# A change to a kernel

A Trainium2 kernel in raw Bass. Each change is traced through the code before it is run; then its result is given, and at the end why.

## The inputs

From the reference program:

~~~python
D_MODEL = 1024
BATCH = 1
SEQ = 256
DEPTH = 2
CTX_LEN = 256
GRID_W = 64
Q_BLOCK = 128
ROPE_BASE = 10000.0
NORM_EPS = 1e-6
MLA_HEADS = 8
MLA_NOPE = 64
MLA_ROPE = 32
MLA_V = 64
Q_LORA = 256
KV_LORA = 128
MLA_WIDTH = MLA_HEADS * MLA_V
CONV_CH = 512
CONV_WIDTH = 31
DIFF_HEADS = 4
DIFF_HD = 64
DIFF_WIDTH = DIFF_HEADS * 2 * DIFF_HD
N_BRANCH = 3
IN_SPLITS = (Q_LORA, KV_LORA, MLA_ROPE, 2 * CONV_CH, DIFF_WIDTH, DIFF_WIDTH, DIFF_WIDTH, N_BRANCH * D_MODEL)
IN_COLS = Q_LORA + KV_LORA + MLA_ROPE + 2 * CONV_CH + 3 * DIFF_WIDTH + N_BRANCH * D_MODEL
N_GROUPS = 4
EXPERTS_PER_GROUP = 8
N_EXPERTS = N_GROUPS * EXPERTS_PER_GROUP
TOP_K_IN_GROUP = 2
EXPERT_FF = 256
kernel_name = 'hybrid_mla_conformer_diffattn_hmoe_block'
~~~

The reference program's inputs, by name, type and shape:

~~~text
x: float32 [1, 256, 1024]
c: float32 [1, 1024]
ctx: float32 [1, 256, 1024]
c_ctx: float32 [1024]
w_ada: float32 [2, 1024, 6144]
b_ada: float32 [2, 6144]
norm1_g: float32 [2, 1024]
w_in: float32 [2, 1024, 6048]
q_norm_g: float32 [2, 256]
w_uq: float32 [2, 256, 768]
kv_norm_g: float32 [2, 128]
w_ukv: float32 [2, 128, 1024]
conv_w: float32 [2, 31, 512]
conv_b: float32 [2, 512]
conv_ln_g: float32 [2, 512]
conv_ln_b: float32 [2, 512]
lam_q1: float32 [2, 64]
lam_k1: float32 [2, 64]
lam_q2: float32 [2, 64]
lam_k2: float32 [2, 64]
diff_subln_g: float32 [2, 128]
w_o_mla: float32 [2, 512, 1024]
w_o_conv: float32 [2, 512, 1024]
w_o_diff: float32 [2, 512, 1024]
w_out: float32 [2, 1024, 1024]
norm2_g: float32 [2, 1024]
w_rg: float32 [2, 1024, 4]
b_rg: float32 [2, 4]
w_re: float32 [2, 1024, 32]
b_re: float32 [2, 32]
w_gate: float32 [2, 32, 1024, 256]
w_up: float32 [2, 32, 1024, 256]
w_down: float32 [2, 32, 256, 1024]
final_g: float32 [1024]
~~~

## The kernel

This version passes the check below. Parts that the changes do not touch are left out, as marked.

~~~python
import math
from contextlib import ExitStack
import numpy as np
import concourse.bass as bass
from concourse import mybir
D = 1024
KD = D // 128
SEQ, CTX = 256, 256
T = CTX + SEQ
DEPTH = 2
GRID_W = 64
ROPE_BASE = 10000.0
# ... lines 13 to 17 left out
NG, EG, FF = 4, 8, 256
NE = NG * EG
# ... lines 20 to 24 left out
NRING = 3
NADA = 12
OVER = 15
NBLK = 48
# ... lines 29 to 50 left out
def build(nc, a):
    f32, i32 = mybir.dt.float32, mybir.dt.int32
    ALU, ACT, AX = mybir.AluOpType, mybir.ActivationFunctionType, mybir.AxisListType
    MUL, ADD, SUB = ALU.mult, ALU.add, ALU.subtract
# ... lines 55 to 59 left out
    def grid(ap, n):
        return ap.rearrange("p (n m) -> p n m", n=n)
    with ctx:
        x = grid(sb("x", [128, KD * T])[:, :], KD)
        h = grid(sb("h", [128, KD * T])[:, :], KD)
        arena = sb("arena", [128, 20720])
# ... lines 66 to 79 left out
        P = grid(sb("P", [128, 4 * 512])[:, :], 4)
        PT = grid(sb("PT", [128, 2 * 512])[:, :], 2)
        con = sb("con", [128, NC])
        vec = grid(sb("vec", [128, 2 * NV])[:, :], 2)
        ones = sb("ones", [128, 128])
        fing = sb("fing", [128, KD])
        silc = sb("silc", [128, 2 * KD * 2])
        silz = sb("silz", [128, KD * 32])[:, :]
        ada = [grid(sb(f"ada{l}", [128, 96])[:, :], 48) for l in range(2)]
        mod = [grid(sb(f"mod{l}", [128, 3 * KD * 2])[:, :], 3 * KD) for l in range(2)]
        st = sb("st", [128, 64])
        am = sb("am", [128, 96])
# ... lines 92 to 97 stand in the diff
        yy = grid(arena[:, m0 + 2048:m0 + 4096], 2)
        stage = grid(arena[:, m0:m0 + 4096], 4)
        xgt = grid(arena[:, m0 + 4096:m0 + 5120], 2)
        gt = grid(arena[:, m0 + 5120:m0 + 5632], 2)
        hid = grid(arena[:, m0 + 5632:m0 + 6144], 2)
        hidt = grid(arena[:, m0 + 6144:m0 + 6400], 2)
        rt = sb("routing", [128, 1824])[:, :]
# ... lines 105 to 113 left out
        bigs = rtile(8 * 128)
        big = [grid(bigs[:, 128 * n_:128 * n_ + 128], 4) for n_ in range(8)]
        col = [rtile(4) for _ in range(10)]
# ... lines 117 to 119 left out
        icol = rtile(4, i32)
        sl = grid(rtile(8, i32), 2)
        tok = rtile(4, i32)
        meta = [rtile(16, i32) for _ in range(2)]
        idx = rtile(NBLK, i32)
        zero = rtile(NBLK, i32)
        PS = [ctx.enter_context(nc.psum_tensor(f"bank{i}", [128, 512], f32)) for i in range(8)]
        BANK = {"a": PS[0], "d": PS[1]}
        CAP = [T // 8, SEQ // 8]
        h2d = [nc.dram_tensor(f"h2_{l}", [8 * CAP[l], D], f32).ap() for l in range(2)]
        yd = [nc.dram_tensor(f"y_{l}", [CAP[l] * NBLK, D], f32).ap() for l in range(2)]
        td = [nc.dram_tensor(f"tok_{l}", [CAP[l] * NBLK, 1], i32).ap() for l in range(2)]
        full = {"a": sem("act_tile_full"), "d": sem("dve_tile_full")}
        empty = {"a": sem("act_tile_empty"), "d": sem("dve_tile_empty")}
# ... lines 134 to 144 left out
        dve_step, pool_step = sem("dve_step"), sem("pool_step")
        out_ready, out_stored = sem("out_ready"), sem("out_stored")
        NAMES = ["sq_ready", "stat_ready", "recip_ready", "modded", "shifted",
                 "conv_v", "conv_sq", "conv_scaled", "conv_act", "conv_out",
                 "rope_part", "rope_pool", "kr_ready", "pool_set", "scores", "scores_max", "exp_ready",
                 "probs_ready", "pt_full", "pt_ready", "pv_full", "attn_out", "merge_part", "yt_ready", "g1_ready", "out_part",
# ... lines 151 to 159 stand in the diff
            return P[:, 2 * (u % 2):2 * (u % 2) + 2, :]
        def attn_units(l):
            tiles = range(0 if l == 0 else 2, 4)
            seen = [CTX if t < CTX // 128 else T for t in range(4)]
            return ([(i, t, seen[t]) for i in range(HA) for t in tiles],
# ... lines 165 to 188 left out
        def wait_apart(eng, sm, value):
            eng.wait_ge(sm, value)
            eng.sem_inc(passed, 1)
# ... lines 192 to 195 left out
        def rcon_at(n):
            return rcon[:, RCON[n][0]:RCON[n][1]]
        ident = con_at("ident")
# ... lines 199 to 225 left out
        def _(pe):
            made = {}
            def begin(b, name):
                n = len(number[b]) + 1
                made["a"], made["d"] = int(b == "a"), int(b == "d")
                assert (name not in number[b])
                number[b][name] = n
                if n > 1:
                    pe.wait_ge(empty[b], n - 1)
                return BANK[b]
            def end(b, ins):
                ins.then_inc(full[b], 1)
# ... lines 238 to 241 left out
            def mm(out, w, rhs, start, stop):
                return nc.tensor.matmul(out, w, rhs, start=start, stop=stop)
# ... lines 244 to 255 left out
            def ada_finish(key):
                for n in ada_behind(key):
                    _, la, u = units[n]
                    ps = begin("d", ("adaT", la, u))
                    pe.wait_ge(empty["d"], number["d"][("ada", la, u)])
                    for m in range(4):
                        last = mm(ps[:, 2 * m:2 * m + 2], ada_tmp(n)[:, 128 * m:128 * m + 128],
# ... lines 263 to 267 left out
            def column_tile(b, name, w, q0, cols=128, kk=KD, src=None):
                ps = begin(b, name)
                for k in range(kk):
                    rhs = src[k][:, q0:T] if isinstance(src, list) else src[:, k, q0:T]
                    last = mm(ps[0:cols, 0:T - q0], w(k), rhs, k == 0, k == kk - 1)
                end(b, last)
            def row_stats(name, parts):
                ps = begin("a", name)
                for c, (src, t) in enumerate(parts):
                    for j, s_ in enumerate(src):
                        last = mm(ps[:, c:c + 1], s_[:, t * 128:t * 128 + 128], ones[:, 0:1],
                                  j == 0, j == len(src) - 1)
                end("a", last)
            def spread(name, cols, q0=0):
                ps = begin("d", name)
# ... lines 283 to 291 stand in the diff
            for n in ada_behind(None):
                ada_unit(units[n])
            ada_finish(None)
            for l in range(DEPTH):
# ... lines 296 to 304 stand in the diff
                                                      ("a", 256, 128, 0), ("d", 384, 32, 0))):
                    column_tile(b, ("lora", l, i), lambda k: w[:, k, c0:c0 + cols], qq, cols, KD, h)
# ... lines 307 to 326 left out
                    column_tile("ad"[i % 2], ("dq", l, i), lambda k: w[:, k, 128 * i:128 * i + 128], q0, 128, KD, h)
# ... lines 328 to 335 left out
                    column_tile("ad"[i % 2], ("uq", l, i), lambda k: wq[:, k, 96 * i:96 * i + 96], q0, 96, 2, lora)
# ... lines 337 to 339 left out
                    column_tile("ad"[i % 2], ("uk", l, i), lambda k: wkv[:, 128 * i:128 * i + 64], 0, 64, 1, lora[:, 2:3])
# ... lines 341 to 349 left out
                    column_tile("ad"[i % 2], ("dk", l, i), lambda k: w[:, k, 128 * i:128 * i + 128], 0, 128, KD, h)
# ... lines 351 to 491 left out
                pe.wait_ge(empty["d"], number["d"][("dnb", l, HD - 1)])
# ... lines 493 to 500 left out
                for c in range(KD):
                    if c % 4 == 0:
                        w = unit(("out", l, c // 4))[:, 0:4096].rearrange("p (k n m) -> p k n m", k=KD, n=4)
                    column_tile("ad"[c % 2], ("out", l, c), lambda k: w[:, k, c % 4, :], q0, 128, KD, yt)
                    if c % 4 == 0:
                        ada_finish(("mg5", l, 0) if c == 0 else ("out", l, 0))
                    if c % 4 == 3:
# ... lines 508 to 541 stand in the diff
                        last = nc.tensor.transpose(PS[2 + par][:, k * C:k * C + C], xg[0:C, par, k * 128:k * 128 + 128],
                                                   ident[0:C, 0:C])
                    last.then_inc(full_sem, 1)
                def up_products(par, slot, full_sem):
                    w = slot.rearrange("p (g k m) -> p g k m", g=2, k=KD)
                    for k in range(KD):
                        for g in range(2):
                            last = mm(PS[4 + par][64 * g:64 * g + C, 0:FF], xgt[:, par, k * C:k * C + C], w[:, g, k, :],
                                      k == 0, k == KD - 1)
                    last.then_inc(full_sem, 1)
                def hidden_turn(par, full_sem):
                    for k in range(2):
                        last = nc.tensor.transpose(PS[0][:, k * C:k * C + C], hid[0:C, par, k * 128:k * 128 + 128],
                                                   ident[0:C, 0:C])
                    last.then_inc(full_sem, 1)
                def down_products(par, slot, full_sem):
                    w = grid(slot, 2)
                    for k in range(2):
                        for n in range(2):
                            last = mm(PS[6 + par][64 * n:64 * n + C, :], hidt[:, par, k * C:k * C + C],
                                      w[:, k, n * 512:n * 512 + 512], k == 0, k == 1)
                    last.then_inc(full_sem, 1)
# ... lines 564 to 597 left out
                with pe.Fori(1, NE // 4 - 1) as i:
                    group(i, False, False)
                group(NE // 4 - 1, False, True)
                do_down(3, NE // 4 - 1)
# ... lines 602 to 631 stand in the diff
            own = [0]
            def f(out, in_, fn, **kw):
                return nc.scalar.activation(out, in_, fn, **kw)
            eps = small[:, 0:1]
            def take(key):
                act.wait_ge(full["a"], A[key])
            def give(ins):
                ins.then_inc(empty["a"], 1)
            def square(s, k, t0, seen):
                if k >= 4:
                    act.wait_ge(s["ssq"], seen + k - 3)
                f(sqt(k)[:, t0 * 128:T], x[:, k, t0 * 128:T], ACT.Square).then_inc(s["sq_ready"], 1)
            def root(key, c0, n, scale, psc=0, done=True):
# ... lines 645 to 661 stand in the diff
            act.wait_ge(lam_sums, 1)
            f(small[:, 5:9], small[:, 1:5], ACT.Exp).then_inc(lam_exps, 1)
            act.wait_ge(consts_set, 2)
            act.wait_ge(x_loaded, 16)
            for l in range(DEPTH):
                s = S[l]
                q0 = 0 if l == 0 else CTX
                qt0, NQ = q0 // 128, T - q0
                nt = 4 - qt0
                SEGS = BOTH if l == 0 else BOTH[1:]
                if l == 1:
# ... lines 673 to 681 stand in the diff
                    f(lora[:, i, t0:T], PS[0][:, 0:T - t0], ACT.Copy)
                    give(f(P[:, p, t0:T], PS[0][:, 0:T - t0], ACT.Square))
                    if i == 0:
                        act.wait_ge(empty["d"], Dn[("lora", l, 1)])
                        f(P[:, 1, q0:T], lora[:, 1, q0:T], ACT.Square)
                f(small[:, 15:16], small[:, 15:16], ACT.Copy).then_inc(s["stat_ready"], 1)
                for j in range(CT):
                    take(("gluG", l, j))
                    if j >= 2:
                        act.wait_ge(empty["d"], Dn[("gluA", l, j - 2)])
# ... lines 692 to 791 left out
                for i in range(HD):
                    f(P[:, i, q0:T], qd[:, i, q0:T], ACT.Square).then_inc(s["stat_ready"], 1)
                gate(2, 0)
                take(("dn", l))
                root(None, 32, HD * nt, 1.0 / (2 * DH))
                for c in range(1, KD):
                    gate(2, c)
# ... lines 799 to 807 stand in the diff
                    if c >= 4:
                        act.wait_ge(s["out_part"], c // 2 - 1)
                    for v, t0, t1 in SEGS:
                        ins = f(P[:, j, t0:t1], PS[0][:, t0 - q0:t1 - q0], ACT.Copy,
                                scale=mod[l][:, 2 * KD + c, v:v + 1])
                    give(ins)
# ... lines 814 to 831 stand in the diff
                    act.wait_ge(s["xgt_full"], i * 4 + j + 1)
                    if not (isinstance(i, int) and 4 * i + j < 2):
                        act.wait_ge(s["gu_full"], i * 4 + j - 1)
                    f(xgt[:, j % 2, 0:KD * C], PS[2 + j % 2][:, 0:KD * C], ACT.Copy).then_inc(s["xgt_ready"], 1)
                def gate_tanh(j, i):
# ... lines 837 to 839 left out
                    f(gt[0:C, j % 2, :], PS[4 + j % 2][0:C, 0:FF], ACT.Tanh, scale=0.5).then_inc(s["gtanh"], 1)
                def y_out(j, i):
                    p = j % 2
                    act.wait_ge(s["y_full"], i * 4 + j + 1)
                    if not (isinstance(i, int) and 4 * i + j < 2):
                        act.wait_ge(s[f"y_stored{p}"], i * 64 + 32 * (j // 2))
                    f(yy[0:64 + C, p, 0:512], PS[6 + p][0:64 + C, :], ACT.Copy).then_inc(s["y_act"], 1)
                    act.wait_ge(s["y_act"], i * 4 + j + 1)
                    for n in range(2):
                        act.dma_start(yrow[0:C, bass.ds(i * 4 + j, 1), n * 512:n * 512 + 512],
                                      yy[64 * n:64 * n + C, p:p + 1, 0:512]).then_inc(s[f"y_stored{p}"], 16)
# ... lines 851 to 859 left out
                with act.Fori(1, NE // 4 - 1) as i:
                    group(i, False, False)
                group(NE // 4 - 1, False, True)
                y_out(3, NE // 4 - 1)
# ... lines 864 to 887 stand in the diff
            own = [0]
            V = nc.vector
            def step(ins):
                own[0] += 1
                ins.then_inc(dve_step, 1)
                dve.wait_ge(dve_step, own[0])
            def stt(out, in0, sc, in1, op0=MUL, op1=MUL):
                return V.scalar_tensor_tensor(out, in0, sc, in1, op0=op0, op1=op1)
            def take(key):
                dve.wait_ge(full["d"], Dn[key])
            def give(ins):
                ins.then_inc(empty["d"], 1)
# ... lines 900 to 911 left out
            def scales(l, which):
                dve.wait_ge(empty["d"], max(Dn[("adaT", l, u)] for u in {0: (0, 1, 2, 3), 1: (8, 9), 2: (4, 5)}[which]))
                if which == 2:
                    V.tensor_scalar(mod[l][:, 16:24, :], ada[l][:, 16:24, :], 0.5, None, MUL).then_inc(S[l]["g1_ready"], 1)
                    dve.wait_ge(S[l]["g1_ready"], 1)
                    return
                c0 = (KD, 4 * KD)[which]
                g = vec_at(l, ("norm1_g", "norm2_g")[which]).unsqueeze(2).to_broadcast([128, KD, 2])
                step(stt(mod[l][:, which * KD:which * KD + KD, :], ada[l][:, c0:c0 + KD, :], 1.0, g, ADD, MUL))
# ... lines 921 to 936 stand in the diff
            step(V.memset(small[:, :], 0.0))
# ... lines 938 to 966 left out
            for l in range(DEPTH):
                s = S[l]
                q0 = 0 if l == 0 else CTX
                qt0, NQ = q0 // 128, T - q0
                nt = 4 - qt0
# ... lines 972 to 979 stand in the diff
                give(V.tensor_copy(lora[64:96, 3, :], PS[1][0:32, :]))
                ada_raw(("lora", l, 0))
                dve.wait_ge(s["pool_set"], 1)
                for j in range(CT):
# ... lines 984 to 986 left out
                    dve.wait_ge(empty["a"], A[("gluG", l, j)])
# ... lines 988 to 1025 left out
                def swapped_sin(dst, src, nth, wait):
                    dve.wait_ge(s["rope_pool"], wait) if wait else dve.wait_ge(full["a"], A[("loraS", l)])
                    for o_, i_ in ((0, 1), (1, 0), (2, 3), (3, 2)):
                        ins = V.tensor_tensor(dst[32 * o_:32 * o_ + 32], src[32 * i_:32 * i_ + 32, :, CTX:T],
# ... lines 1030 to 1083 left out
                def conv_norm(u):
                    if u == 2:
                        take(("lnMb", l))
                        for c in range(CT):
                            ins = V.tensor_tensor(cv[:, c, q0:T], cv[:, c, q0:T], PS[1][:, q0:T], op=SUB)
# ... lines 1089 to 1189 left out
                for c in range(1, KD, 2):
                    take(("out", l, c))
                    for v, t0, t1 in SEGS:
                        ins = stt(x[:, c, t0:t1], PS[1][:, t0 - q0:t1 - q0], mod[l][:, 2 * KD + c, v:v + 1],
                                  x[:, c, t0:t1], MUL, ADD)
                    give(ins)
                    if c % 4 == 3:
# ... lines 1197 to 1210 stand in the diff
                    return r.unsqueeze(1).to_broadcast([128, nt, n])
                def first_max(values, n, desc, top, tmp, hot, best):
# ... lines 1213 to 1223 left out
                for t in range(nt):
                    ins = V.tensor_tensor(B[0][:, t, :].rearrange("p (g e) -> p g e", g=NG),
# ... lines 1226 to 1231 left out
                V.tensor_tensor(col[4][:, 0:nt], col[3][:, 0:nt], col[2][:, 0:nt], op=SUB).then_inc(s["gexp_in"], 1)
                V.tensor_tensor(B[4], B[2], B[3], op=ADD).then_inc(s["mask_ready"], 1)
# ... lines 1234 to 1237 left out
                step(V.tensor_scalar(col[8][:, 0:nt], col[7][:, 0:nt], 0.5, None, MUL))
                step(V.tensor_tensor(col[9][:, 0:nt], col[8][:, 0:nt], col[5][:, 0:nt], op=MUL))
                C = NQ // 8
                half_up = 1.0 / (2 * C) - 0.5
# ... lines 1242 to 1248 stand in the diff
                dve.wait_ge(empty["d"], Dn[("rank", l)])
                for sh in (1, 2, 4, 8, 16):
                    step(V.tensor_copy(cum2[:, 0:sh], cum[:, 0:sh]))
                    step(V.tensor_tensor(cum2[:, sh:NE], cum[:, sh:NE], cum[:, 0:NE - sh], op=ADD))
# ... lines 1253 to 1264 left out
                for m in range(2):
                    step(V.tensor_tensor(B[7], B[1], B[2 + m], op=MUL))
                    step(V.reduce_sum(col[0][:, 0:nt], B[7], AX.X))
                    step(V.tensor_copy(sl[:, m, 0:nt], col[0][:, 0:nt]))
                step(V.tensor_tensor(cmp15, cum.unsqueeze(1).to_broadcast([128, OVER, NE]),
                                     rcon_at("nth").unsqueeze(2).to_broadcast([128, OVER, NE]), op=ALU.is_le))
# ... lines 1271 to 1276 stand in the diff
                    if not (isinstance(i, int) and 4 * i + j < 2):
                        dve.wait_ge(s["ht_full"], i * 4 + j - 1)
                    stt(hid[0:C, p, :], gt[0:C, p, :], 1.0, PS[4 + p][0:C, 0:FF], ADD, MUL).then_inc(hid_half, 1)
# ... lines 1280 to 1282 left out
                def hidden_copy(j, i):
                    p = j % 2
                    dve.wait_ge(s["ht_full"], i * 4 + j + 1)
                    if not (isinstance(i, int) and 4 * i + j < 2):
                        dve.wait_ge(s["y_full"], i * 4 + j - 1)
                    V.tensor_copy(hidt[:, p, 0:2 * C], PS[0][:, 0:2 * C]).then_inc(s["hidt_ready"], 1)
# ... lines 1289 to 1292 left out
                group(0)
                with dve.Fori(1, NE // 4) as i:
# ... lines 1295 to 1314 stand in the diff
                        for k in range(4):
                            xs = x[:, 4 * half + k, (qt0 + t) * 128:(qt0 + t) * 128 + 128]
                            ins = stt(xs, PS[1][:, k * 128:k * 128 + 128], ada[l][:, 5 * KD + 4 * half + k, v:v + 1],
# ... lines 1318 to 1327 stand in the diff
            A, Dn = number["a"], number["d"]
            own = [0]
            G = nc.gpsimd
            def step(ins):
                own[0] += 1
                ins.then_inc(pool_step, 1)
# ... lines 1334 to 1344 stand in the diff
            for l in range(DEPTH):
                pool.dma_start(td[l].rearrange("(r b) o -> r (b o)", b=NBLK), zero[0:CAP[l], :]).then_inc(zeroed, 16)
            for l in range(DEPTH):
                s = S[l]
                q0 = 0 if l == 0 else CTX
                qt0, NQ = q0 // 128, T - q0
                nt = 4 - qt0
                if l == 1:
                    pool.wait_ge(empty["d"], Dn[("mix", 0, 3, 1)])
                G.memset(arena[:, 16384:16384 + CT * 2 * UP], 0.0).then_inc(s["pool_set"], 1)
                add_squares(s, range(KD), 0, 0)
                pool.wait_ge(s["pool_set"], 1)
                if l == 0:
                    G.memset(arena[:, 0:D], 0.0).then_inc(pool_step, 1)
# ... lines 1359 to 1407 left out
                pool.wait_ge(s["h2_stored"], 16 * nt)
                def gather(j, i):
# ... lines 1410 to 1412 left out
                    G.tensor_copy(icol[0:C, p:p + 1], idx[0:C, bass.ds(i * 4 + j, 1)]).then_inc(s["icol_ready"], 1)
                    wait_apart(pool, s["icol_ready"], i * 4 + j + 1)
                    pool.indirect_dma_start(out=xg[0:C, p, :], out_offset=None, in_=h2d[l][:, :],
                                            in_offset=bass.IndirectOffsetOnAxis(ap=icol[0:C, p:p + 1], axis=0)) \
# ... lines 1417 to 1419 left out
                with pool.Fori(1, NE // 4) as i:
                    for j in range(4):
                        gather(j, i)
# ... lines 1423 to 1444 stand in the diff
        @block.sync
        def _(sp):
            Dn = number["d"]
            sp.dma_start(silc[:, 16:32], a["cvec"]).then_inc(loaded, 16)
            sp.dma_start(vec, a["vecs"]).then_inc(loaded, 16)
            sp.dma_start(con[:, :], a["con"]).then_inc(loaded, 16)
            sp.dma_start(fing[:, :], a["final_g"]).then_inc(loaded, 16)
            sp.dma_start(rcon, a["rcon"]).then_inc(loaded, 16)
            def load(n):
                kind, l, i = units[n]
                slot, src = ring[:, n % NRING, :], a["out_w" if kind == "out" else kind[:2] if kind[:2] in ("mg", "mo") else kind]\
                    [l, int(kind[2]) if kind[:2] in ("mg", "mo") else i]
                if n >= NRING:
                    b, e = unit_end[units[n - NRING]]
                    sp.wait_ge(full[b], e)
                sp.dma_start(slot[:, 0:src.shape[1]], src).then_inc(ring_ready[n % NRING], 16)
# ... lines 1461 to 1472 left out
            for l in range(DEPTH):
# ... lines 1474 to 1481 left out
                sp.wait_ge(full[b], e)
                last = {m % NRING: unit_end[units[m]] for m in range(n - NRING, n)}
                for j in range(4):
                    if j in last:
                        sp.wait_ge(full[last[j][0]], last[j][1])
                    expert(l, j, 0, j)
                if l == 0:
                    sp.wait_ge(full["d"], Dn[("router", 0)])
                    sp.dma_start(wr, a["router"][1]).then_inc(router_loaded, 16)
# ... lines 1491 to 1493 left out
                sp.wait_ge(s["slots_ready"], 1)
                nx = sp.value_load(meta[l][0:1, 15:16], min_val=0, max_val=OVER)
# ... lines 1496 to 1511 stand in the diff
def tables():
    con = np.zeros((128, NC), np.float32)
# ... lines 1514 to 1530 left out
    for n_, v in (("desc4", np.arange(NG, 0, -1)), ("desc32", np.arange(NE, 0, -1)), ("expert", np.arange(NE)),
                  ("nth", np.arange(OVER))):
# ... lines 1533 to 1541 left out
    A = np.asarray
# ... lines 1543 to 1597 left out
~~~

## The check

Each version is built for the chip and then run in the instruction-level simulator with its race detector on. The run must end, and the outputs must be finite and agree with the reference within bounds. A version can fail by a data race, a semaphore race, a deadlock, NaN or inf, wrong values, a read of memory that it has not written, or a refusal by the build. The simulator fills memory that was never written with NaN and refuses most reads of bytes that still belong to an earlier tile.

## Change 1, to the kernel above

~~~diff
--- before.py
+++ after.py
@@ -92,6 +92,7 @@
         small = sb("small", [128, 16])
         wr = grid(sb("wr", [128, KD * (NG + NE)])[:, :], KD)
         wd = grid(arena[:, 0:8192], 4)
+        yg = grid(arena[:, 0:8192], 8)
         gu = [ring[:, 0, 0:4096], ring[:, 1, 0:4096], ring[:, 2, 0:4096], arena[:, 8192:12288]]
         m0 = 12288
         xg = grid(arena[:, m0:m0 + 2048], 2)
@@ -151,9 +152,10 @@
                  "h2_stored", "gexp_in", "gexp", "mask_ready", "slots_ready", "tokens_moved", "icol_ready",
                  "xg_ready0", "xg_ready1", "xgt_full", "xgt_ready", "gu_ready0", "gu_ready1", "gu_ready2", "gu_ready3",
                  "wd_ready0", "wd_ready1", "wd_ready2", "wd_ready3", "gu_full", "gtanh", "hid_ready", "ht_full", "hidt_ready", "ssq",
-                 "y_full", "y_act", "y_stored0", "y_stored1", "yg_ready0", "yg_ready1", "yg_mixed",
+                 "y_full", "y_act", "y_stored0", "y_stored1", "yg_ready0", "yg_ready1", "weights_ready",
                  "ov_w", "ov_icol", "ov_xg", "ov_pe", "ov_act", "ov_dve", "ov_stored"]
         S = [{n: sem(f"{n}_{l}") for n in NAMES} for l in range(DEPTH)]
+        rstd = PT[:, 0, :]
         def sqt(k):
             return P[:, 3, :] if k == 0 else (lora[:, 0, :], lora[:, 1, :], P[:, 2, :])[k % 3]
         def dprob(u):
@@ -283,9 +285,18 @@
                 for t, c in cols:
                     last = mm(ps[:, t * 128:t * 128 + 128], st[:, c:c + 1].to_broadcast([128, 128]), ident, True, True)
                 end("d", last)
-            def norm_stats(l, which, t0, seen):
-                pe.wait_ge(S[l]["ssq"], seen)
-                row_stats((which, l), [([P[:, 3]], t) for t in range(t0, 4)])
+            def norm_sums(l, which, t0, n, early):
+                s = S[l]
+                ps = begin("a", (which, l))
+                order = [4, 5, 6, 7] if early else [5, 6, 7, 4]
+                for k in order:
+                    if k == 4:
+                        pe.wait_ge(s["ssq"], 4 * (n + 1))
+                    else:
+                        pe.wait_ge(s["sq_ready"], n * KD + k + 1)
+                    src = P[:, 3] if k == 4 else sqt(k)
+                    last = mm(ps[:, t0 * 128:T], ones[:, :], src[:, t0 * 128:T], k == order[0], k == order[-1])
+                end("a", last)
             pe.wait_ge(loaded, 16 * 5)
             pe.wait_ge(consts_set, 2)
             pe.wait_ge(silc_ready, 1)
@@ -296,9 +307,7 @@
                 s = S[l]
                 q0 = 0 if l == 0 else CTX
                 qt0 = q0 // 128
-                norm_stats(l, "n1", 0, KD - 1)
-                pe.wait_ge(s["recip_ready"], 1)
-                spread(("n1b", l), [(t, t) for t in range(4)])
+                norm_sums(l, "n1", 0, 0, False)
                 pe.wait_ge(s["shifted"], 2 * KD)
                 w = grid(unit(("lora", l, 0))[:, 0:KD * LW], KD)
                 for i, (b, c0, cols, qq) in enumerate((("a", 0, 128, q0), ("d", 128, 128, q0),
@@ -508,34 +517,33 @@
                         used(("out", l, c // 4))
                         ada_units(("out", l, c // 4))
                 ada_finish(("out", l, 1))
-                norm_stats(l, "n2", qt0, 2 * (KD - 1))
-                pe.wait_ge(s["recip_ready"], 5)
-                spread(("n2b", l), [(t, 48 + t - qt0) for t in range(qt0, 4)])
-                pe.wait_ge(s["shifted"], 2 * KD + (2 if l == 0 else 1) * KD)
+                norm_sums(l, "n2", qt0, 1, True)
                 pe.wait_ge(router_loaded, 16 * (l + 1))
                 ps = begin("d", ("router", l))
-                for t in range(qt0, 4):
-                    for k in range(KD):
+                for k in range(KD):
+                    pe.wait_ge(s["shifted"], 2 * KD + (2 if l == 0 else 1) * (k + 1))
+                    for t in range(qt0, 4):
                         last = mm(ps[:, (t - qt0) * 36:(t - qt0) * 36 + 36], h[:, k, t * 128:t * 128 + 128],
-                                  wr[:, k, :], k == 0, k == KD - 1)
+                                  wr[:, k, :], (k, t) == (0, qt0), (k, t) == (KD - 1, 3))
                 end("d", last)
-                for t in range(qt0, 4):
-                    for half in range(2):
-                        b = "ad"[half]
-                        ps = begin(b, ("h2", l, t, half))
-                        for k in range(4):
-                            last = nc.tensor.transpose(ps[:, k * 128:k * 128 + 128],
-                                                       h[:, 4 * half + k, t * 128:t * 128 + 128], ident)
-                        end(b, last)
+                def h2_turn(tiles):
+                    for t in tiles:
+                        for half in range(2):
+                            ps = begin("a", ("h2", l, t, half))
+                            for k in range(4):
+                                last = nc.tensor.transpose(ps[:, k * 128:k * 128 + 128],
+                                                           h[:, 4 * half + k, t * 128:t * 128 + 128], ident)
+                            end("a", last)
+                h2_turn(range(qt0, qt0 + 2))
                 TT = 4 - qt0
                 pe.wait_ge(s["mask_ready"], 1)
                 ps = begin("d", ("rank", l))
-                for t in range(TT):
-                    for j in range(t + 1):
-                        mm(ps[:, t * 32:t * 32 + 32], ones[:, :] if j < t else rcon_at("tri"), big[4][:, j, :], j == 0, j == t)
                 for j in range(TT):
-                    last = mm(ps[:, 128:160], ones[:, :], big[4][:, j, :], j == 0, j == TT - 1)
+                    for t in range(j, TT + 1):
+                        last = mm(ps[:, t * 32:t * 32 + 32], ones[:, :] if j < t else rcon_at("tri"), big[4][:, j, :],
+                                  j == t == 0, (j, t) == (TT - 1, TT))
                 end("d", last)
+                h2_turn(range(qt0 + 2, 4))
                 C = (T - q0) // 8
                 def gather_turn(par, full_sem):
                     for k in range(KD):
@@ -602,30 +610,35 @@
                 nx = pe.value_load(meta[l][0:1, 15:16], min_val=0, max_val=OVER)
                 with pe.If(nx > 0):
                     pe.wait_ge(s["y_act"], NE)
-                    with pe.Fori(0, OVER) as j:
-                        with pe.If(nx > j):
-                            wait_apart(pe, s["ov_xg"], 16 * j + 16)
-                            gather_turn(0, s["ov_pe"])
-                            pe.wait_ge(s["ov_w"], 48 * j + 48)
-                            pe.wait_ge(s["ov_act"], 3 * j + 1)
-                            up_products(0, gu[0], s["ov_pe"])
-                            wait_apart(pe, s["ov_dve"], 3 * j + 2)
-                            hidden_turn(0, s["ov_pe"])
-                            pe.wait_ge(s["ov_dve"], 3 * j + 3)
-                            down_products(0, wd[:, 0, :], s["ov_pe"])
+                    def extra(j):
+                        wait_apart(pe, s["ov_xg"], 16 * j + 16)
+                        gather_turn(0, s["ov_pe"])
+                        pe.wait_ge(s["ov_w"], 48 * j + 48)
+                        pe.wait_ge(s["ov_act"], 3 * j + 1)
+                        up_products(0, gu[0], s["ov_pe"])
+                        wait_apart(pe, s["ov_dve"], 3 * j + 2)
+                        hidden_turn(0, s["ov_pe"])
+                        pe.wait_ge(s["ov_dve"], 3 * j + 3)
+                        down_products(0, wd[:, 0, :], s["ov_pe"])
+                    extra(0)
+                    with pe.If(nx > 1):
+                        with pe.Fori(1, OVER) as j:
+                            with pe.If(nx > j):
+                                extra(j)
+                pe.wait_ge(s["weights_ready"], 1)
                 for t in range(qt0, 4):
-                    pe.wait_ge(s["yg_mixed"], t - qt0 + 1)
+                    pe.wait_ge(s[f"yg_ready{(t - qt0) % 2}"], 32 * ((t - qt0) // 2) + 32)
                     for half in range(2):
                         ps = begin("d", ("mix", l, t, half))
                         for k in range(4):
-                            last = nc.tensor.transpose(ps[:, k * 128:k * 128 + 128],
-                                                       xg[:, (t - qt0) % 2, (4 * half + k) * 128:(4 * half + k) * 128 + 128],
-                                                       ident)
+                            for m in range(2):
+                                n = 2 * (t - qt0) + m
+                                c = (4 * half + k) * 128
+                                last = mm(ps[:, k * 128:k * 128 + 128], yg[:, n, c:c + 128],
+                                          bigs[:, 128 * n:128 * n + 128], m == 0, m == 1)
                         end("d", last)
             s = S[1]
-            norm_stats(1, "nf", 2, 3 * (KD - 1))
-            pe.wait_ge(s["recip_ready"], 6)
-            spread(("nfb", 1), [(t, 52 + t - 2) for t in range(2, 4)])
+            norm_sums(1, "nf", 2, 2, False)
         @block.scalar
         def _(act):
             A, Dn = number["a"], number["d"]
@@ -645,17 +658,15 @@
                 ins = f(st[:, c0:c0 + n], PS[0][:, psc:psc + n], ACT.Sqrt, scale=scale, bias=eps)
                 if done:
                     give(ins)
-            def shifts(s, l, name, segs, col0, base):
-                n = 0
+            def norm_root(key, t0):
+                take(key)
+                give(f(rstd[:, t0 * 128:T], PS[0][:, t0 * 128:T], ACT.Sqrt, scale=1.0 / D, bias=eps))
+            def shifts(s, l, segs, which, base):
                 for k in range(KD):
+                    act.wait_ge(s["modded"], base + k + 1)
                     for v, t0, t1 in segs:
-                        n += 1
-                        if n < KD * len(segs):
-                            act.wait_ge(s["modded"], base + n)
-                        else:
-                            act.wait_ge(empty["d"], Dn[name])
-                        f(h[:, k, t0:t1], h[:, k, t0:t1], ACT.Identity, bias=ada[l][:, col0 + k, v:v + 1]) \
-                            .then_inc(s["shifted"], 1)
+                        f(h[:, k, t0:t1], h[:, k, t0:t1], ACT.Identity, scale=mod[l][:, which * KD + k, v:v + 1],
+                          bias=ada[l][:, 3 * KD * which + k, v:v + 1]).then_inc(s["shifted"], 1)
             BOTH = [(1, 0, CTX), (0, CTX, T)]
             act.wait_ge(loaded, 16 * 5)
             f(silc[:, 0:16], silc[:, 16:32], ACT.Tanh, scale=0.5).then_inc(silc_tanh, 1)
@@ -673,9 +684,8 @@
                     act.wait_ge(empty["d"], Dn[("mix", 0, 3, 1)])
                 for k in range(KD):
                     square(s, k, 0, 0)
-                take(("n1", l))
-                root(("n1", l), 0, 4, 1.0 / D)
-                shifts(s, l, ("n1b", l), BOTH, 0, 0)
+                norm_root(("n1", l), 0)
+                shifts(s, l, BOTH, 0, 0)
                 for i, p in ((0, 0), (2, 2)):
                     take(("lora", l, i))
                     t0 = q0 if i == 0 else 0
@@ -799,9 +809,9 @@
                 act.wait_ge(s["g1_ready"], 1)
                 def square_pair(c):
                     act.wait_ge(s["out_part"], c // 2 + 1)
-                    square(s, c, qt0, KD - 1)
+                    square(s, c, qt0, 4)
                     act.wait_ge(empty["d"], Dn[("out", l, c + 1)])
-                    square(s, c + 1, qt0, KD - 1)
+                    square(s, c + 1, qt0, 4)
                 for c in range(0, KD, 2):
                     take(("out", l, c))
                     j = (c // 2) % 2
@@ -814,18 +824,20 @@
                     if c:
                         square_pair(c - 2)
                 square_pair(KD - 2)
-                take(("n2", l))
-                root(None, 48, nt, 1.0 / D)
-                shifts(s, l, ("n2b", l), SEGS, 3 * KD, 2 * KD - 1)
-                for t in range(nt):
-                    take(("h2", l, qt0 + t, 0))
-                    give(f(stage[:, t, 0:512], PS[0][:, :], ACT.Copy))
-                    act.wait_ge(empty["a"], A[("h2", l, qt0 + t, 0)])
-                    act.wait_ge(empty["d"], Dn[("h2", l, qt0 + t, 1)])
-                    act.dma_start(h2d[l][t * 128:t * 128 + 128, :], stage[:, t, :]).then_inc(s["h2_stored"], 16)
+                norm_root(("n2", l), qt0)
+                shifts(s, l, SEGS, 1, KD)
+                def h2_store(tiles):
+                    for t in tiles:
+                        for half in range(2):
+                            take(("h2", l, qt0 + t, half))
+                            give(f(stage[:, t, 512 * half:512 * half + 512], PS[0][:, :], ACT.Copy))
+                        act.wait_ge(empty["a"], A[("h2", l, qt0 + t, 1)])
+                        act.dma_start(h2d[l][t * 128:t * 128 + 128, :], stage[:, t, :]).then_inc(s["h2_stored"], 16)
+                h2_store(range(0, 2))
                 act.wait_ge(s["gexp_in"], 1)
                 f(g4[1][:, 0:nt, :], g4[0][:, 0:nt, :], ACT.Exp)
                 f(col[5][:, 0:nt], col[4][:, 0:nt], ACT.Exp).then_inc(s["gexp"], 1)
+                h2_store(range(2, nt))
                 C = NQ // 8
                 yrow = yd[l].rearrange("(r b) d -> r b d", b=NBLK)
                 def xgt_copy(j, i):
@@ -864,24 +876,27 @@
                 nx = act.value_load(meta[l][0:1, 15:16], min_val=0, max_val=OVER)
                 with act.If(nx > 0):
                     act.wait_ge(s["y_stored0"], 32 * NE // 2)
-                    with act.Fori(0, OVER) as j:
-                        with act.If(nx > j):
-                            act.wait_ge(s["ov_pe"], 4 * j + 1)
-                            f(xgt[:, 0, 0:KD * C], PS[2][:, 0:KD * C], ACT.Copy).then_inc(s["ov_act"], 1)
-                            act.wait_ge(s["ov_pe"], 4 * j + 2)
-                            f(gt[0:C, 0, :], PS[4][0:C, 0:FF], ACT.Tanh, scale=0.5).then_inc(s["ov_act"], 1)
-                            act.wait_ge(s["ov_pe"], 4 * j + 4)
-                            f(yy[0:64 + C, 0, 0:512], PS[6][0:64 + C, :], ACT.Copy).then_inc(s["ov_act"], 1)
-                            act.wait_ge(s["ov_act"], 3 * j + 3)
-                            for n in range(2):
-                                act.dma_start(yrow[0:C, bass.ds(NE + j, 1), n * 512:n * 512 + 512],
-                                              yy[64 * n:64 * n + C, 0:1, 0:512]).then_inc(s["ov_stored"], 16)
-                            wait_apart(act, s["ov_stored"], 32 * j + 32)
+                    def extra(j):
+                        act.wait_ge(s["ov_pe"], 4 * j + 1)
+                        f(xgt[:, 0, 0:KD * C], PS[2][:, 0:KD * C], ACT.Copy).then_inc(s["ov_act"], 1)
+                        act.wait_ge(s["ov_pe"], 4 * j + 2)
+                        f(gt[0:C, 0, :], PS[4][0:C, 0:FF], ACT.Tanh, scale=0.5).then_inc(s["ov_act"], 1)
+                        act.wait_ge(s["ov_pe"], 4 * j + 4)
+                        f(yy[0:64 + C, 0, 0:512], PS[6][0:64 + C, :], ACT.Copy).then_inc(s["ov_act"], 1)
+                        act.wait_ge(s["ov_act"], 3 * j + 3)
+                        for n in range(2):
+                            act.dma_start(yrow[0:C, bass.ds(NE + j, 1), n * 512:n * 512 + 512],
+                                          yy[64 * n:64 * n + C, 0:1, 0:512]).then_inc(s["ov_stored"], 16)
+                        wait_apart(act, s["ov_stored"], 32 * j + 32)
+                    extra(0)
+                    with act.If(nx > 1):
+                        with act.Fori(1, OVER) as j:
+                            with act.If(nx > j):
+                                extra(j)
             act.wait_ge(empty["d"], Dn[("mix", 1, 3, 1)])
             for k in range(KD):
-                square(S[1], k, 2, 2 * (KD - 1))
-            take(("nf", 1))
-            root(None, 52, 2, 1.0 / D)
+                square(S[1], k, 2, 8)
+            norm_root(("nf", 1), 2)
         @block.vector
         def _(dve):
             A, Dn = number["a"], number["d"]
@@ -921,16 +936,14 @@
             def recip(s, c0, n, key):
                 dve.wait_ge(empty["a"], A[key])
                 V.reciprocal(st[:, c0:c0 + n], st[:, c0:c0 + n]).then_inc(s["recip_ready"], 1)
-            def norm_apply(l, s, key, segs, which, q0):
-                take(key)
+            def norm_rstd(s, key, t0, nth):
+                dve.wait_ge(empty["a"], A[key])
+                V.reciprocal(rstd[:, t0 * 128:T], rstd[:, t0 * 128:T]).then_inc(s["recip_ready"], 1)
+                dve.wait_ge(s["recip_ready"], nth)
+            def norm_apply(s, t0):
                 for k in range(KD):
-                    for v, t0, t1 in segs:
-                        ins = stt(h[:, k, t0:t1], x[:, k, t0:t1], mod[l][:, which * KD + k, v:v + 1],
-                                  PS[1][:, t0:t1])
-                        if (k, t1) == (KD - 1, T):
-                            give(ins)
-                        else:
-                            ins.then_inc(s["modded"], 1)
+                    V.tensor_tensor(h[:, k, t0 * 128:T], x[:, k, t0 * 128:T], rstd[:, t0 * 128:T], op=MUL) \
+                        .then_inc(s["modded"], 1)
             BOTH = [(1, 0, CTX), (0, CTX, T)]
             V.memset(ones[:, :], 1.0).then_inc(consts_set, 1)
             step(V.memset(silz, 0.0))
@@ -972,8 +985,8 @@
                 SEGS = BOTH if l == 0 else BOTH[1:]
                 seqs = slice(0 if l == 0 else 1, 2)
                 scales(l, 0)
-                recip(s, 0, 4, ("n1", l))
-                norm_apply(l, s, ("n1b", l), BOTH, 0, 0)
+                norm_rstd(s, ("n1", l), 0, 1)
+                norm_apply(s, 0)
                 take(("lora", l, 1))
                 give(V.tensor_copy(lora[:, 1, q0:T], PS[1][:, 0:NQ]))
                 take(("lora", l, 3))
@@ -1197,14 +1210,11 @@
                         ada_raw(("out", l, c // 4))
                         ada_finish(("out", l, c // 4))
                 scales(l, 1)
-                recip(s, 48, nt, ("n2", l))
-                norm_apply(l, s, ("n2b", l), SEGS, 1, q0)
+                norm_rstd(s, ("n2", l), qt0, 5)
+                norm_apply(s, qt0)
                 take(("router", l))
                 give(V.tensor_tensor(lg[:, 0:nt, :], grid(PS[1][:, 0:36 * nt], nt),
                                      vec_at(l, "b_r").unsqueeze(1).to_broadcast([128, nt, NG + NE]), op=ADD))
-                for t in range(nt):
-                    take(("h2", l, qt0 + t, 1))
-                    give(V.tensor_copy(stage[:, t, 512:1024], PS[1][:, :]))
                 def over(c, n):
                     return c[:, 0:nt].unsqueeze(2).to_broadcast([128, nt, n])
                 def row(r, n):
@@ -1242,7 +1252,7 @@
                 extra, cum, cum2, dvec = c32[0], c32[1], c32[2], c32[3]
                 take(("rank", l))
                 step(V.tensor_copy(B[5], grid(PS[1][:, 0:32 * nt], nt)))
-                step(V.tensor_scalar(extra, PS[1][:, 128:160], 1.0 / C, half_up - 1.0 / C, MUL, ADD))
+                step(V.tensor_scalar(extra, PS[1][:, 32 * nt:32 * nt + 32], 1.0 / C, half_up - 1.0 / C, MUL, ADD))
                 step(V.tensor_scalar(extra, extra, ROUND, None, ADD))
                 step(V.tensor_scalar(extra, extra, -ROUND, 0.0, ADD, ALU.max))
                 give(V.tensor_copy(cum, extra))
@@ -1271,6 +1281,9 @@
                 step(V.reduce_sum(ov15[:, 0:OVER], cmp15, AX.X))
                 step(V.tensor_copy(ov15[:, OVER:OVER + 1], cum[:, NE - 1:NE]))
                 V.tensor_copy(meta[l], ov15).then_inc(s["slots_ready"], 1)
+                for n in range(2 * nt):
+                    ins = V.tensor_scalar(bigs[:, 128 * n:128 * n + 128], ident, col[8 + n % 2][:, n // 2:n // 2 + 1], None, MUL)
+                ins.then_inc(s["weights_ready"], 1)
                 def hidden(j, i):
                     p = j % 2
                     dve.wait_ge(s["gtanh"], i * 4 + j + 1)
@@ -1295,20 +1308,20 @@
                     group(i)
                 nx = dve.value_load(meta[l][0:1, 15:16], min_val=0, max_val=OVER)
                 with dve.If(nx > 0):
-                    with dve.Fori(0, OVER) as j:
-                        with dve.If(nx > j):
-                            dve.wait_ge(s["ov_act"], 3 * j + 2)
-                            stt(hid[0:C, 0, :], gt[0:C, 0, :], 1.0, PS[4][0:C, 0:FF], ADD, MUL).then_inc(s["ov_dve"], 1)
-                            dve.wait_ge(s["ov_dve"], 3 * j + 1)
-                            V.tensor_tensor(hid[0:C, 0, :], hid[0:C, 0, :], PS[4][64:64 + C, 0:FF], op=MUL) \
-                                .then_inc(s["ov_dve"], 1)
-                            dve.wait_ge(s["ov_pe"], 4 * j + 3)
-                            V.tensor_copy(hidt[:, 0, 0:2 * C], PS[0][:, 0:2 * C]).then_inc(s["ov_dve"], 1)
+                    def extra(j):
+                        dve.wait_ge(s["ov_act"], 3 * j + 2)
+                        stt(hid[0:C, 0, :], gt[0:C, 0, :], 1.0, PS[4][0:C, 0:FF], ADD, MUL).then_inc(s["ov_dve"], 1)
+                        dve.wait_ge(s["ov_dve"], 3 * j + 1)
+                        V.tensor_tensor(hid[0:C, 0, :], hid[0:C, 0, :], PS[4][64:64 + C, 0:FF], op=MUL) \
+                            .then_inc(s["ov_dve"], 1)
+                        dve.wait_ge(s["ov_pe"], 4 * j + 3)
+                        V.tensor_copy(hidt[:, 0, 0:2 * C], PS[0][:, 0:2 * C]).then_inc(s["ov_dve"], 1)
+                    extra(0)
+                    with dve.If(nx > 1):
+                        with dve.Fori(1, OVER) as j:
+                            with dve.If(nx > j):
+                                extra(j)
                 for t in range(nt):
-                    p = t % 2
-                    dve.wait_ge(s[f"yg_ready{p}"], 32 * (t // 2) + 32)
-                    step(V.tensor_scalar(xg[:, p, :], xg[:, p, :], col[8][:, t:t + 1], None, MUL))
-                    stt(xg[:, p, :], yy[:, p, :], col[9][:, t:t + 1], xg[:, p, :], MUL, ADD).then_inc(s["yg_mixed"], 1)
                     v = 1 if qt0 + t < 2 else 0
                     for half in range(2):
                         take(("mix", l, qt0 + t, half))
@@ -1318,10 +1331,9 @@
                                       xs, MUL, ADD)
                         give(ins)
             s = S[1]
-            recip(s, 52, 2, ("nf", 1))
-            take(("nfb", 1))
+            norm_rstd(s, ("nf", 1), 2, 6)
             for k in range(KD):
-                ins = stt(h[:, k, CTX:T], x[:, k, CTX:T], fing[:, k:k + 1], PS[1][:, CTX:T])
+                ins = stt(h[:, k, CTX:T], x[:, k, CTX:T], fing[:, k:k + 1], rstd[:, CTX:T])
             ins.then_inc(out_ready, 1)
         @block.gpsimd
         def _(pool):
@@ -1334,11 +1346,11 @@
                 pool.wait_ge(pool_step, own[0])
             def add_squares(s, ks, t0, n):
                 for k in ks:
-                    if k == 0:
+                    if k == 0 or k > 4:
                         continue
                     pool.wait_ge(s["sq_ready"], n * KD + k + 1)
                     if k > 1:
-                        pool.wait_ge(s["ssq"], n * (KD - 1) + k - 1)
+                        pool.wait_ge(s["ssq"], n * 4 + k - 1)
                     G.tensor_tensor(P[:, 3, t0 * 128:T], P[:, 3, t0 * 128:T], sqt(k)[:, t0 * 128:T], op=ADD) \
                         .then_inc(s["ssq"], 1)
             pool.wait_ge(table_zero, 1)
@@ -1423,22 +1435,24 @@
                 nx = pool.value_load(meta[l][0:1, 15:16], min_val=0, max_val=OVER)
                 with pool.If(nx > 0):
                     pool.wait_ge(s["xgt_full"], NE - 1)
-                    with pool.Fori(0, OVER) as j:
-                        with pool.If(nx > j):
-                            G.tensor_copy(icol[0:C, 0:1], idx[0:C, bass.ds(NE + j, 1)]).then_inc(s["ov_icol"], 1)
-                            wait_apart(pool, s["ov_icol"], j + 1)
-                            pool.indirect_dma_start(out=xg[0:C, 0, :], out_offset=None, in_=h2d[l][:, :],
-                                                    in_offset=bass.IndirectOffsetOnAxis(ap=icol[0:C, 0:1], axis=0)) \
-                                .then_inc(s["ov_xg"], 16)
-                            wait_apart(pool, s["ov_stored"], 32 * j + 32)
+                    def extra(j):
+                        G.tensor_copy(icol[0:C, 0:1], idx[0:C, bass.ds(NE + j, 1)]).then_inc(s["ov_icol"], 1)
+                        wait_apart(pool, s["ov_icol"], j + 1)
+                        pool.indirect_dma_start(out=xg[0:C, 0, :], out_offset=None, in_=h2d[l][:, :],
+                                                in_offset=bass.IndirectOffsetOnAxis(ap=icol[0:C, 0:1], axis=0)) \
+                            .then_inc(s["ov_xg"], 16)
+                        wait_apart(pool, s["ov_stored"], 32 * j + 32)
+                    extra(0)
+                    with pool.If(nx > 1):
+                        with pool.Fori(1, OVER) as j:
+                            with pool.If(nx > j):
+                                extra(j)
                 for p in range(2):
                     pool.wait_ge(s[f"y_stored{p}"], 32 * NE // 2)
                 for t in range(nt):
                     p = t % 2
-                    if t >= 2:
-                        pool.wait_ge(full["d"], Dn[("mix", l, qt0 + t - 2, 1)])
-                    for buf, m in ((xg, 0), (yy, 1)):
-                        pool.indirect_dma_start(out=buf[:, p, :], out_offset=None, in_=yd[l][:, :],
+                    for m in range(2):
+                        pool.indirect_dma_start(out=yg[:, 2 * t + m, :], out_offset=None, in_=yd[l][:, :],
                                                 in_offset=bass.IndirectOffsetOnAxis(ap=sl[:, m, t:t + 1], axis=0)) \
                             .then_inc(s[f"yg_ready{p}"], 16)
             add_squares(S[1], range(KD), 2, 2)
@@ -1496,16 +1510,22 @@
                 with sp.If(nx > 0):
                     sp.wait_ge(s["gu_full"], NE - 3)
                     sp.wait_ge(s["y_full"], NE - 3)
-                    with sp.Fori(0, OVER) as j:
-                        with sp.If(nx > j):
-                            e = sp.value_load(meta[l][0:1, bass.ds(j, 1)], min_val=0, max_val=NE - 1)
-                            for m, n_ in enumerate(("w_gate", "w_up")):
-                                sp.dma_start(gu[0][:, 2048 * m:2048 * m + 2048].unsqueeze(1),
-                                             a[n_][l][bass.ds(e, 1)].rearrange("e p n -> p e n")).then_inc(s["ov_w"], 16)
-                            sp.dma_start(wd[:, 0:1, :], a["w_down"][l][bass.ds(e, 1)].rearrange("e p n -> p e n")) \
-                                .then_inc(s["ov_w"], 16)
-                            wait_apart(sp, s["ov_stored"], 32 * j + 32)
+                    def extra(j):
+                        e = sp.value_load(meta[l][0:1, bass.ds(j, 1)], min_val=0, max_val=NE - 1)
+                        for m, n_ in enumerate(("w_gate", "w_up")):
+                            sp.dma_start(gu[0][:, 2048 * m:2048 * m + 2048].unsqueeze(1),
+                                         a[n_][l][bass.ds(e, 1)].rearrange("e p n -> p e n")).then_inc(s["ov_w"], 16)
+                        sp.dma_start(wd[:, 0:1, :], a["w_down"][l][bass.ds(e, 1)].rearrange("e p n -> p e n")) \
+                            .then_inc(s["ov_w"], 16)
+                        wait_apart(sp, s["ov_stored"], 32 * j + 32)
+                    extra(0)
+                    with sp.If(nx > 1):
+                        with sp.Fori(1, OVER) as j:
+                            with sp.If(nx > j):
+                                extra(j)
                 sp.wait_ge(s["gu_full"], NE)
+                for p in range(2):
+                    sp.wait_ge(s[f"yg_ready{p}"], 32 * (2 if l == 0 else 1))
             sp.wait_ge(out_ready, 1)
             sp.dma_start(a["out"].rearrange("(k p) t -> p k t", p=128), h[:, :, CTX:T]).then_inc(out_stored, 16)
             sp.wait_ge(out_stored, 16)
~~~

### Trace

**Step 1. Hunks in order.**
- Names: `yg` views `arena[:, 0:8192]` as 8 blocks of 1024, the same bytes as `wd`. `yg_mixed` becomes `weights_ready`, and `rstd = PT[:, 0, :]` is new.
- PE `norm_sums` replaces `norm_stats` and `spread`: bank 0, `ssq`, `sq_ready`.
- PE router and rank loops are reordered in bank 1. All h2 transposes move to bank 0.
- Overflow loops on PE, ACT, DVE, pool and SP peel `extra(0)`.
- PE mix becomes matmuls of `yg` with diagonals in `bigs`, waiting on `weights_ready` and `yg_ready0/1`.
- ACT: `norm_root`, new `shifts`, `square` bases 4 and 8, `h2_store`.
- DVE: `norm_rstd`, `norm_apply` and diagonal weights. The `xg`/`yy` mix is removed.
- Pool: squares only for k 1..4. The `full["d"]` wait between gathers is removed.
- SP: waits on `yg_ready0/1` at the layer end.

**Step 2. Square slots.** Could a square be overwritten before it is read? `sqt` gives k=1 lora1, 2 P2, 3 lora0, 4 lora1, 5 P2, 6 lora0, 7 lora1. ACT waits `seen + k - 3`: k=4 waits 1, k=5 waits 2, k=6 waits 3, k=7 waits 4. Each is the pool addition that consumed the slot's earlier tenant. At the end 5, 6 and 7 sit in three separate slots and P3 holds 0..4. Pool makes 4 increments per norm, so the bases 0, 4, 8 and the PE wait `4 * (n + 1)` agree. `sq_ready` thresholds are `n * KD + k + 1` at 8 per norm.

**Step 3. Norm matmul.** `ones` is [128,128] and `src` has up to 512 columns, so the output fits one 2 KiB bank. The first entry of `order` starts and the last stops, in both orders. With t0=2 the output is columns 256:512, and `norm_root` reads those columns. Every partition receives the column sum, so `rstd` is already broadcast.

**Step 4. `rstd` ordering.** ACT gives bank 0 after writing it, DVE waits that give, inverts, then waits `recip_ready` 1, 5 or 6, the same ordinals that PE used before. ACT's next overwrite follows its waits on all `modded` increments. Attention's use of PT lies in left-out lines. The out projection precedes n2, and the final norm follows the last mix.

**Step 5. Modulation.** DVE now increments `modded` 8 times per norm. ACT waits 1..8 and then 9..16 (`base = KD`). The scale `mod[l][:, which * KD + k]` is written by a `step` before `norm_apply`. Bias columns are 0 and 24, as before. `shifted` becomes 16 in n1, then 16 + 2(k+1) or 16 + (k+1), matching the PE router waits.

**Step 6. Router and rank flags.** Does one start for several column groups lose sums? The Trainium skill's PSUM page says that the first matmul clears bits over the whole bank and quadrants, and that later unflagged matmuls overwrite where the bit is clear and add where it is set. Router starts only at (0, qt0), and the other t columns overwrite once at k=0. Rank starts at j=t=0. At j=0, t runs 0..TT, touching every 32-column block once; j=1 adds from t=1. The total lands at 32*TT, which DVE reads as `32 * nt`. Both sums are right.

**Step 7. h2 in bank 0.** PE issues four tiles (two t, two halves), then rank, then the rest. ACT drains four, does the exponentials after `gexp_in`, then drains the rest. DVE raises `gexp_in` and `mask_ready` after router without needing h2, so no cycle appears. For l=1 the second ranges are empty on both engines. Pool waits `h2_stored` at 16*nt before expert gathers, so the later `hidden_turn` writes to PS[0] follow ACT's last read.

**Step 8. Overflow peel.** Each engine does j=0 under nx>0 and j=1.. under nx>1 with an inner test. Thresholds such as 16j+16 and 3j+2 are unchanged.

**Step 9. Diagonals.** n=2t+m uses `col[8 + m][:, t]`. The output is `yg.T @ diag`, which is feature by token scaled by the token weight, summed over m. Per-k starts clear bits only, so earlier finished columns keep their data. `weights_ready` orders DVE's writes before PE. Rank's read of `big[4]` finished before DVE's `take(("rank", l))`.

**Step 10. `yg` over `wd`.** Pool waits both `y_stored` at 512, and each overflow pass waits `ov_stored`, so every down product has read `wd` before a gather lands. Layer 1's expert loads on SP wait for late PE units, which follow the mix reads.

**Step 11. `yg_ready` counts.** For l=0, nt=4. Pool now runs `for t in range(nt)` and `for m in range(2)` with no wait inside: eight indirect DMAs. `p = t % 2`, so `yg_ready0` receives t=0 (two DMAs, 32) and t=2 (two DMAs, 32), and `yg_ready1` receives t=1 and t=3.

PE waits for t=0 on `yg_ready0` with `32 * 0 + 32 = 32`, for t=1 on `yg_ready1` at 32, then 64 for each. The removed line `pool.wait_ge(full["d"], Dn[("mix", l, qt0 + t - 2, 1)])` formerly kept t=2 from being issued until PE had passed the wait for t=0.

What stops t=2's increments from helping meet 32? Both pairs can be in flight. The DMA page says sixteen engines finish independently, each posting +1, that nothing orders DMAs across engines, and that two DMAs in flight on one semaphore let a later one's early completions fill the count. For instance, 15+15 from t=0 and 2 from t=2 makes 32 with some of t=0 not landed. Shared issue on the pool queue is not completion order.

The SP waits at 64 cover only the end of the layer and do not separate the pairs. So `wait_ge(yg_ready0, 32)` can be met by different increments, and PE's read of `yg` blocks 0 and 1 is then unordered with their writes. For l=1, nt=2 and 32 is the total, so only layer 0 is exposed.

**Step 12. Weighing.** The norms, router, rank, overflow and diagonals hold on the printed lines. The fault is step 11: an ambiguous intermediate count on `yg_ready0` and `yg_ready1` in layer 0. The unordered `yg` read is its consequence, so the semaphore race ranks first. The forecast is that the detector reports it at the layer 0 mix. The remaining doubt is whether it treats gathers on one queue as ordered in completion.

Verdict before the run: it fails with a semaphore race (chance of passing: 17 in 100).

### Result

The version failed with a data race.

~~~text
RaceCondition: Single-core race (core 0)
READ(routing) without proper synchronization with prior op WRITE(routing) which is DVE instruction #570, but this READ is only synchronized with DVE instructions through #569.
Prior Instruction I-7341 : DVE TensorTensor wait:S[dve_tile_full]>=95 out=[dt.float32@routing_set+215:[[1824, 128], [1, 144]]] in=[dt.float32@bank1_set:[[512, 128], [1, 144]], dt.float32@vec_set+460:[[992, 128], [0, 4], [1, 36]]] op=AluOpType.add  update:S[dve_tile_empty]++1
Current Instruction I-7342 : DVE TensorReduce out=[dt.float32@routing_set+1431:[[1824, 128], [1, 4]]] in=[dt.float32@routing_set+215:[[1824, 128], [36, 4], [1, 4]]] op=AluOpType.max axis=AxisListType.X  update:S[dve_step]++1
~~~

## Trying a fix

DVE instruction #570, I-7341, adds router logits into `lg` at routing+215 and increments `empty["d"]`. The next one, I-7342, a max reduction, reads those bytes; it is synchronized only through #569. Before the change, `take(("h2", l, qt0 + t, 1))` stood between them, and PE's `begin("d", ...)` for that tile waited for the router give. Moving h2 to bank 0 deleted that indirect completion wait. DVE must wait for its own give, directly after it, before any reader.

The removed Pool wait leaves a related slip, found by step 11: in layer 0, t=2 increments can fill `yg_ready0`'s 32, and t=3's `yg_ready1`'s, before t=0 or t=1 lands. Waiting for each semaphore's full total removes the ambiguous count and keeps the early gathers.

~~~diff
--- before.py
+++ after.py
@@ -628,5 +628,5 @@
                 pe.wait_ge(s["weights_ready"], 1)
                 for t in range(qt0, 4):
-                    pe.wait_ge(s[f"yg_ready{(t - qt0) % 2}"], 32 * ((t - qt0) // 2) + 32)
+                    pe.wait_ge(s[f"yg_ready{(t - qt0) % 2}"], 32 * (TT // 2))
                     for half in range(2):
                         ps = begin("d", ("mix", l, t, half))
@@ -1216,4 +1216,5 @@
                 give(V.tensor_tensor(lg[:, 0:nt, :], grid(PS[1][:, 0:36 * nt], nt),
                                      vec_at(l, "b_r").unsqueeze(1).to_broadcast([128, nt, NG + NE]), op=ADD))
+                dve.wait_ge(empty["d"], Dn[("router", l)])
                 def over(c, n):
                     return c[:, 0:nt].unsqueeze(2).to_broadcast([128, nt, n])
~~~

The new DVE wait counts the router addition itself, so the reduction follows its write without needing any later PE tile. Each `yg_ready` wait becomes 64 in layer 0 and 32 in layer 1, exactly what Pool's gathers supply without waiting for PE, so neither wait adds a cycle. No memory or semaphore is added. The remaining risk is a later fault hidden by this early stop, chiefly where the diagonals overwrite `bigs` or left-out code uses its bytes. Chance of passing: 80 in 100.

The patched version passed the check.

The run confirms both hunks together, in the check and not on a chip. The DVE wait cures the reported race and gives up nothing from the change. The `yg_ready` hunk is not proven alone. It cures the ambiguous count, but gives up overlap: in layer 0, mixing t=0 now waits for t=2's gathers. The forecast's "without waiting for PE" is true only of mix tiles; `y_stored` depends on PE's down products.

## Why change 1 failed

The Trainium skill's VectorE page gives the deciding rule: program order and the DRAIN do not make a same-engine read-after-write safe. `give` only raises `empty["d"]`; the removed takes had protected the logits through PE.

On a chip the hazard is real in kind. That page measured stale scalars and roughly the last 32 bf16 columns of a tail; this reduce reads no further than column 111 of 144, so whether it would read stale data is unclear and not run.

The trace in hindsight. Step 1 listed DVE's changes without the deleted h2 loop, and step 7 followed those tiles only on PE and ACT. Step 7 concluded "no cycle appears": it tested for deadlock and never asked what DVE's `take(("h2", l, qt0 + t, 1))` had been ordering. Step 12 then counted the router as sound, although step 6 had checked only its PSUM sums. The printed code gave the warning: `give` is a bare `then_inc`, unlike `step`, which waits, and the wait printed directly after the add, in the deleted loop, was gone. The reader itself stands in left-out lines; the message shows that it is the next instruction after the add and carries no wait.

Step 11's arithmetic recounts correctly. The increments of t=2 are ordered neither after PE's wait for 32 nor after the increments which that wait counts, so the hazard is real, and the patched version no longer has it. The first run stopped before the layer 0 mix, and no run kept the old count with the DVE wait added, so whether the checker reports the count is not run. The error was ranking it first: the logits are read earlier in the layer than the mix.

To carry over. When a change deletes a semaphore wait on an engine, or moves the tile it waited for to another engine, check whether that wait also ordered the engine behind its own earlier writes, and find what now orders the next read of those bytes.
